# A change to a kernel

A Trainium2 kernel in Tile. Each change is traced through the code before it is run; then its result is given, and at the end why.

## The inputs

From the reference program:

~~~python
D_MODEL = 1024
BATCH = 1
SEQ = 256
DEPTH = 1
N_HEADS_A = 8
N_KV_HEADS_A = 2
HEAD_DIM_A = 64
IDX_HEADS = 8
IDX_DIM = 64
TOPK_MAX = 256
Q_BLOCK = 128
CONV_CH = 512
CONV_WIDTH = 31
N_MEM = 256
MEM_HEADS = 4
MEM_HEAD_DIM = 128
N_BRANCHES = 3
N_GROUPS = 4
EXPERTS_PER_GROUP = 8
N_EXPERTS = N_GROUPS * EXPERTS_PER_GROUP
TOP_K_INNER = 2
D_FF_EXPERT = 256
ROPE_THETA = 10000.0
EPS = 1e-6
SPLIT_SIZES = (
    N_HEADS_A * HEAD_DIM_A,
    N_KV_HEADS_A * HEAD_DIM_A,
    N_KV_HEADS_A * HEAD_DIM_A,
    IDX_HEADS * IDX_DIM,
    IDX_DIM,
    IDX_HEADS,
    2 * CONV_CH,
    MEM_HEADS * MEM_HEAD_DIM,
    N_BRANCHES * D_MODEL,
)
IN_COLS = sum(SPLIT_SIZES)
DEPTH_2 = 2
HEAD_DIM = 64
MIX_WIDTH = D_MODEL
ATT_Q_HEADS = (MIX_WIDTH // 2) // HEAD_DIM
ATT_KV_HEADS = 2
ATT_GROUP = ATT_Q_HEADS // ATT_KV_HEADS
ATT_WIDTH = ATT_Q_HEADS * HEAD_DIM
ATT_KV_WIDTH = ATT_KV_HEADS * HEAD_DIM
WINDOW = 128
BLOCK = 128
RWKV_HEADS = (MIX_WIDTH // 4) // HEAD_DIM
N_MOD = 9
def setup_inputs(seed=0):
    out = dict(first_inputs(seed))
    for name, value in second_inputs(seed + 1).items():
        if name != "x":
            out[name + "_2"] = value
    return out
def setup_inputs(seed=0):
    import zlib
    import numpy as np
    out = dict(_drawn_inputs(seed))
    spreads = {}
    factors = {'b_gate': 8.0,
     'ln_b': 4.933,
     'g_mem': 3.443,
     'g_qm': 8.0,
     'g_km': 3.572,
     'b_re': 8.0,
     'att_q_gain_2': 7.604,
     'att_k_gain_2': 7.569,
     'att_sinks_2': 12.271,
     'rwkv_w_w2_2': 8.0,
     'rwkv_a0_2': 3.63,
     'rwkv_a_w2_2': 4.054,
     'rwkv_k_k_2': 2.67,
     'rwkv_gn_w_2': 3.482,
     'rwkv_gn_b_2': 21.868}
    for name, (base, spread) in spreads.items():
        noise = np.random.default_rng([zlib.crc32(name.encode()), seed]).standard_normal(out[name].shape)
        drawn = base * np.exp(spread * noise) if base else spread * noise
        out[name] = __import__('jax').numpy.asarray(drawn.astype(out[name].dtype))
    for name, factor in factors.items():
        out[name] = (out[name] * factor).astype(out[name].dtype)
    return out
~~~

## The kernel

This version passes the check below. Parts that the changes do not touch are left out, as marked.

~~~python
import math
from contextlib import ExitStack, contextmanager
import numpy as np
import concourse.bacc as bacc
import concourse.bass as bass
import concourse.tile as tile
from concourse import mybir
from concourse.bass_utils import run_bass_kernel_spmd
F32 = mybir.dt.float32
F32R = mybir.dt.float32r
I32 = mybir.dt.int32
AF = mybir.ActivationFunctionType
ALU = mybir.AluOpType
AX = mybir.AxisListType
PSUM = bass.MemoryType.PSUM
P = 128
D = 1024
KT = D // P
S = 256
NT = S // P
DFF = 2816
FT = DFF // P
EPS = 1e-6
GN_EPS = 64e-5
NEG = -1e30
GONE = -3e38
CAP = 32
CHUNK = 2048
BEHIND = 2000
MEM_SCALE = 128 ** -0.5
def _offsets(spec):
    off, at = {}, 0
    for name, n in spec:
        off[name] = (at, n)
        at += n
    return off, at
PV_SPEC = [("g_mix", 8), ("g_mem", 8), ("g_ffn", 8), ("b_gate", 24), ("conv_w", 124), ("conv_b", 4),
           ("ln_g", 4), ("ln_b", 4), ("b_r", 1), ("c", 8)]
for _l in range(2):
    PV_SPEC += [(f"b_ada{_l}", 72), (f"g_ffn1{_l}", 8), (f"g_mix{_l}", 8), (f"g_ffn2{_l}", 8),
                (f"conv_w{_l}", 6), (f"mu{_l}", 8), (f"a0{_l}", 2), (f"k_k{_l}", 2), (f"k_a{_l}", 2),
                (f"r_k{_l}", 2), (f"gn_w{_l}", 2), (f"gn_b{_l}", 2)]
PV_OFF, PV_N = _offsets(PV_SPEC)
BV_SPEC = [("g_qa", 64), ("g_k3", 192), ("g_qm", 128), ("g_km", 128)]
for _l in range(2):
    BV_SPEC += [(f"sinks{_l}", 8), (f"q_gain{_l}", 64), (f"k_gain{_l}", 64)]
BV_OFF, BV_N = _offsets(BV_SPEC)
CS_SPEC = [("ident", 128), ("ones", 128), ("rope", 256), ("bias", 512), ("tri", 256), ("blk", 128),
           ("iota", 32)]
CS_OFF, CS_N = _offsets(CS_SPEC)
def _constants():
    c = np.zeros((P, CS_N), np.float32)
    def put(name, a):
        o, n = CS_OFF[name]
        c[:, o : o + n] = np.asarray(a, np.float32).reshape(P, n)
    p = np.arange(P)
    put("ident", np.eye(P))
    put("ones", np.ones((P, P)))
    inv = np.float32(10000.0) ** (-np.arange(32, dtype=np.float32) / np.float32(32))
    ang = np.arange(S, dtype=np.float32)[:, None] * inv[None, :].astype(np.float32)
    cs, sn = np.cos(ang), np.sin(ang)
    rope = np.concatenate([cs, cs, -sn, sn], axis=1).reshape(NT, P, 128).transpose(1, 0, 2)
    put("rope", rope)
    causal = np.where(p[None, :] <= p[:, None], 0.0, NEG)
    prev = np.where(p[None, :] > p[:, None], 0.0, NEG)
    put("bias", np.concatenate([np.zeros((P, P)), causal, prev, causal], axis=1))
    strict = (p[:, None] < p[None, :]).astype(np.float32)
    incl = (p[:, None] <= p[None, :]).astype(np.float32)
    put("tri", np.concatenate([strict, incl], axis=1))
    put("blk", (p[:, None] // 64 == p[None, :] // 64))
    put("iota", np.broadcast_to(np.arange(32), (P, 32)))
    return c
def _level_masks():
    p = np.arange(P)
    lv = []
    for l in range(7):
        s, t = p[:, None] >> l, p[None, :] >> l
        lv.append(((s >> 1) == (t >> 1)) & (s % 2 == 0) & (t % 2 == 1))
    return np.concatenate(lv, axis=1).astype(np.float32)
class Stream:
    def __init__(self, K, name):
        self.K, self.ap, self.at, self.live = K, K.aps[name], 0, None
    def raw(self):
        n = self.ap.shape[-1]
        t = self.K.wraw.tile([P, CHUNK], F32, tag="w", name=f"w{self.K.uid()}")
        self.K.nc.sync.dma_start(t[:, :n], self.ap[self.at])
        self.at += 1
        return t
    def split(self):
        n = self.ap.shape[-1]
        w = self.raw()
        out = []
        half = n // 2
        self.K.fill(1)
        for i in range(2):
            out.append(self.K.split(w[:, i * half : (i + 1) * half], half))
        return out
    def tiles(self):
        while True:
            for hi, lo in self.split():
                for j in range(hi.shape[-1] // P):
                    yield hi[:, j * P : (j + 1) * P], lo[:, j * P : (j + 1) * P]
class Kern:
    def __init__(self, ctx, tc, aps):
        self.ctx, self.tc, self.nc, self.aps = ctx, tc, tc.nc, aps
        self.n = 0
        self.filler = None
        self.px, self.bank = "", "pb"
        self.bufs = {"sq": 2, "nt": 2, "adap": 1, "pa": 2, "pb": 2}
        nc = self.nc
        pool = lambda name, bufs, **k: ctx.enter_context(tc.tile_pool(name=name, bufs=bufs, **k))
        self.const = pool("const", 1)
        self.wraw = pool("wraw", 5)
        self.wsp = pool("wsp", 3)
        self.xp = pool("xp", 1)
        self.hp = pool("hp", 2)
        self.small = pool("small", 3)
        self.pmm = pool("pmm", 3, space=PSUM)
        self.paux = pool("paux", 4, space=PSUM)
        cs = self.const.tile([P, CS_N], F32, name="cs")
        pv = self.const.tile([P, PV_N], F32, name="pv")
        bv = self.const.tile([P, BV_N], F32, name="bv")
        nc.scalar.dma_start(cs, aps["cs"])
        nc.scalar.dma_start(pv, aps["pv"])
        nc.scalar.dma_start(bv, aps["bv"])
        self.cs_t, self.pv_t, self.bv_t = cs, pv, bv
        self.ident = self.C("ident")
        self.ones = self.C("ones")
        self.mhalf = self.const.tile([P, 8], F32, name="mhalf")
        nc.gpsimd.memset(self.mhalf, -0.5)
    def uid(self):
        self.n += 1
        return self.n
    def C(self, name):
        o, n = CS_OFF[name]
        return self.cs_t[:, o : o + n]
    def PV(self, name):
        o, n = PV_OFF[name]
        return self.pv_t[:, o : o + n]
    def BV(self, name):
        o, n = BV_OFF[name]
        return self.bv_t[:, o : o + n]
    @contextmanager
    def on(self, name, bank):
        old = self.px, self.bank
        self.px, self.bank = name, bank
        yield
        self.px, self.bank = old
    def T(self, pool, shape, tag, dt=F32):
        if tag in ("g1", "g2", "b4", "ca", "cyt", "cy") or pool is self.small:
            tag = self.px + tag
        kw = {"bufs": self.bufs[tag]} if tag in self.bufs else {}
        return pool.tile(shape, dt, tag=tag, name=f"{tag}{self.uid()}", **kw)
    def S(self, n, tag="sm"):
        return self.T(self.small, [P, n], f"{tag}{n}")
    def mm(self):
        return self.T(self.pmm, [P, 512], "mm")
    def aux(self):
        return self.T(self.paux, [P, 512], self.bank)
    def split(self, w, n):
        hi = self.T(self.wsp, [P, CHUNK // 2], "wh", F32R)
        lo = self.T(self.wsp, [P, CHUNK // 2], "wl", F32R)
        self.nc.scalar.activation(hi[:, :n], w, AF.Copy)
        self.nc.vector.tensor_sub(lo[:, :n], w, hi[:, :n].bitcast(F32))
        return hi[:, :n], lo[:, :n]
    def mm3(self, out, a, b, start, stop):
        nc = self.nc
        nc.tensor.matmul(out, a[0], b[0], start=start, stop=False)
        nc.tensor.matmul(out, a[0], b[1], start=False, stop=False)
        nc.tensor.matmul(out, a[1], b[0], start=False, stop=stop)
    def X(self):
        hi, lo = self.T(self.xp, [P, KT, S], "xh", F32R), self.T(self.xp, [P, KT, S], "xl", F32R)
        return [hi[:, k, :] for k in range(KT)], [lo[:, k, :] for k in range(KT)], (hi, lo)
    def fm(self, tiles, n, kts, X, consume, lead=False):
        for i in range(0, n, 2):
            if lead and i == 0:
                ps = [self.mm()[:, :S], self.mm()[:, :S]]
                ws = [next(tiles) for _ in range(2 * kts)]
                order = [(j, kt) for kt in range(kts) for j in range(2)]
            else:
                both = self.mm()
                ps = [both[:, :S], both[:, S:]]
                ws = None
                order = [(j, kt) for j in range(2) for kt in range(kts)]
            for j, kt in order:
                w = ws[j * kts + kt] if ws else next(tiles)
                self.mm3(ps[j], w, (X[0][kt], X[1][kt]), kt == 0, kt == kts - 1)
            consume(i, ps)
    def tm(self, stream, n, X, nchunk=2):
        ps = [self.mm()[:, :n] for _ in range(NT)]
        kt = 0
        for c in range(nchunk):
            for hi, lo in stream.split():
                for j in range(KT // nchunk // 2):
                    for tt in range(NT):
                        s = slice(tt * P, tt * P + P)
                        self.mm3(ps[tt], (X[0][kt][:, s], X[1][kt][:, s]),
                                 (hi[:, j * n : (j + 1) * n], lo[:, j * n : (j + 1) * n]), kt == 0, kt == KT - 1)
                    kt += 1
        return ps
    def rstd(self, ssq, n, scale, eps):
        t = self.S(n)
        r = self.S(n)
        self.nc.vector.tensor_scalar(t, ssq, scale, eps, op0=ALU.mult, op1=ALU.add)
        self.nc.gpsimd.tensor_tensor(r, t, self.mhalf[:, :n], op=ALU.pow)
        return r
    def tok_bc(self, r):
        ps = self.aux()[:, :S]
        for tt in range(NT):
            self.nc.tensor.matmul(ps[:, tt * P : tt * P + P], r[:, tt : tt + 1].to_broadcast([P, P]), self.ident,
                                  start=True, stop=True)
        return ps
    def rms_stats(self, src, kts, scale, eps):
        ssq = [self.aux()[:, :1], self.mm()[:, :1]]
        for kt in range(kts):
# ... lines 216 to 226 left out
    def norm(self, src, g, sh, X):
        nc = self.nc
        r = self.rms_stats(src, KT, 1.0 / D, EPS)
        for kt in range(KT):
            t = self.T(self.xp, [P, S], "nt")
            nc.vector.scalar_tensor_tensor(t, src[:, kt, :], g[:, kt : kt + 1], r, op0=ALU.mult, op1=ALU.mult)
            hi, lo = X[0][kt], X[1][kt]
            if sh is None:
                nc.scalar.activation(hi, t, AF.Copy)
                nc.vector.tensor_sub(lo, t, hi.bitcast(F32))
            else:
                s = sh[:, kt : kt + 1]
                nc.scalar.activation(hi, t, AF.Identity, bias=s, scale=1.0)
                nc.vector.scalar_tensor_tensor(lo, t, s, hi.bitcast(F32), op0=ALU.add, op1=ALU.subtract)
    def hilo(self, ps, hi, lo):
        self.nc.scalar.activation(hi, ps, AF.Copy)
        self.nc.vector.tensor_sub(lo, ps, hi.bitcast(F32))
    def rope_tables(self, pool, gain, heads, tag):
# ... lines 245 to 247 left out
        rope = self.C("rope").rearrange("p (t a b) -> p t a b", t=NT, a=4)
# ... lines 249 to 257 left out
        return cg, sg
    def rope(self, pool, src, cos, sin, heads, out):
        nc = self.nc
        t = self.T(pool, [P, heads, 64], "g2" if heads > 4 else "g1")
        nc.vector.tensor_tensor(out, src, cos, op=ALU.mult)
        nc.vector.tensor_tensor(t[:, :, 0:32], src[:, :, 32:64], sin[:, :, 0:32], op=ALU.mult)
        nc.vector.tensor_tensor(t[:, :, 32:64], src[:, :, 0:32], sin[:, :, 32:64], op=ALU.mult)
        nc.vector.tensor_add(out, out, t)
    def head_rms(self, pool, ps, heads, hd, out):
        nc = self.nc
        n = heads * hd
        sq = self.T(pool, [P, n], "g2")
        nc.scalar.activation(sq, ps, AF.Square)
        ssq = self.S(heads)
        nc.vector.reduce_sum(ssq, sq.rearrange("p (h d) -> p h d", h=heads), axis=AX.X)
        r = self.rstd(ssq, heads, 1.0 / hd, EPS)
        nc.vector.tensor_tensor(out, ps.rearrange("p (h d) -> p h d", h=heads),
                                r.unsqueeze(2).to_broadcast([P, heads, hd]), op=ALU.mult)
    def tposes(self, srcs):
        ps = self.aux()
        for i, s in enumerate(srcs):
            self.nc.tensor.transpose(ps[:, i * P : i * P + P], s, self.ident)
        return ps
    def attention(self, pool, qT, kb, vtok, bias, sink, out_hi, out_lo):
        nc = self.nc
        for tt in range(NT):
# ... lines 284 to 286 left out
            for t in range(4):
                ps = self.aux()[:, : 2 * nk].rearrange("p (a b) -> p a b", a=2)
                nc.tensor.matmul(ps, qT[:, t, tt * P : tt * P + P], kb[:, :, :nk], start=True, stop=True)
                s = self.T(pool, [P, 2, nk], "g2")
                nc.vector.scalar_tensor_tensor(s, ps, 0.125, bias[tt].unsqueeze(1).to_broadcast([P, 2, nk]),
                                               op0=ALU.mult, op1=ALU.add)
                mx = self.S(2, "mx")
# ... lines 294 to 300 left out
                for a in range(2):
                    nc.scalar.activation(s[:, a, :], s[:, a, :], AF.Exp, bias=nmx[:, a : a + 1], scale=1.0,
                                         accum_out=sm[:, a : a + 1])
                if sink is not None:
# ... lines 305 to 309 left out
                nc.vector.reciprocal(rc, sm)
                nc.gpsimd.tensor_tensor(s, s, rc.unsqueeze(2).to_broadcast([P, 2, nk]), op=ALU.mult)
                tp = self.tposes([s[:, a, kt * P : kt * P + P] for kt in range(nkt) for a in range(2)])
                tp = tp.rearrange("p (k a b) -> p k a b", k=2, a=2)
                for kt in range(nkt):
                    nc.scalar.copy(pT[kt][:, :, t, :], tp[:, kt])
            po = self.aux()
            for kv in range(2):
                for kt in range(nkt):
                    nc.tensor.matmul(po[kv * 64 : kv * 64 + 64, :], vtok[:, kt, kv * 64 : kv * 64 + 64],
                                     pT[kt][:, kv].rearrange("p t q -> p (t q)"), start=kt == 0, stop=kt == nkt - 1)
            sl = slice(tt * P, tt * P + P)
            self.hilo(po.rearrange("p (t q) -> p t q", t=4), out_hi[:, :, sl], out_lo[:, :, sl])
    def block1(self):
        nc, aps = self.nc, self.aps
        with ExitStack() as es:
            self.bufs.update(dg1=3, dg2=3, db4=3, mg2=2, mb4=4, cg1=3, o8=4)
            sc = es.enter_context(self.tc.tile_pool(name="b1", bufs=1))
            o8 = lambda dt=F32: self.T(sc, [P, 2, 4, S], "o8", dt)
            xT = self.T(self.hp, [P, KT, S], "h")
            nc.sync.dma_start(xT, aps["xT"])
            X = self.X()
            self.norm(xT, self.PV("g_mix"), None, X)
            mT = self.T(self.wraw, [P, KT, S], "w")
            nc.sync.dma_start(mT, aps["mT"])
            with self.on("c", "pb"):
                u = self.conv_glu(sc, X)
                y = self.conv_taps(u, self.T(self.hp, [P, KT, S], "h")[:, :4, :])
            with self.on("m", "pb"):
                hi, lo = (o8(F32R).rearrange("p a k s -> p (a k) s") for _ in range(2))
                M = [hi[:, k, :] for k in range(KT)], [lo[:, k, :] for k in range(KT)]
                with self.on("", "pb"):
                    self.norm(mT, self.PV("g_mem"), None, M)
            with self.on("d", "pa"):
                qiT, qaT, kba, kbi, va, wi = self.dsa_in(sc, X)
                oa = o8(F32R)
                bias = self.dsa_index(sc, qiT, kbi, wi)
                self.attention(sc, qaT, kba, va, bias, None, oa[:, 0], oa[:, 1])
            with self.on("m", "pb"):
                kmT, vm = self.memory_kv(sc, M)
                qmT = self.memory_q(sc, X)
            with self.on("c", "pb"):
                ob = o8(F32R)
                self.conv_norm(sc, y, ob)
            with self.on("m", "pb"):
                om = o8(F32R)
                self.memory_attention(sc, kmT, vm, qmT, om)
            bg = self.half_vec(self.PV("b_gate"), 24)
            acc = self.T(self.hp, [P, KT, S], "h")
            gm = o8().rearrange("p a k s -> p (a k) s")
            gs, bs = Stream(self, "w_gt").tiles(), Stream(self, "w_br").tiles()
            def gate(b, dst):
                def f(i, ps):
                    for j in range(2):
                        col = b * KT + i + j
                        nc.scalar.activation(dst(i + j), ps[j], AF.Tanh, bias=bg[:, col : col + 1], scale=0.5)
                return f
            def mult(g, ps):
                nc.vector.scalar_tensor_tensor(g, g, 1.0, ps, op0=ALU.add, op1=ALU.mult)
            def branch_b(i, ps):
                for j in range(2):
                    mult(acc[:, i + j, :], ps[j])
            def branch_m(i, ps):
                for j in range(2):
                    mult(gm[:, i + j, :], ps[j])
                    nc.gpsimd.tensor_tensor(acc[:, i + j, :], acc[:, i + j, :], gm[:, i + j, :], op=ALU.add)
            self.fm(gs, KT, KT, X, gate(1, lambda n: acc[:, n, :]))
            self.fm(gs, KT, KT, X, gate(2, lambda n: gm[:, n, :]))
            self.fm(bs, KT, 4, self.rows(ob), branch_b)
            self.fm(bs, KT, 4, self.rows(om), branch_m)
            for p in range(0, KT, 2):
                th = [self.T(self.xp, [P, S], "nt") for _ in range(2)]
                def branch_a(i, ps):
                    for j in range(2):
                        mult(th[j], ps[j])
                        nc.vector.tensor_add(acc[:, p + j, :], acc[:, p + j, :], th[j])
                self.fm(gs, 2, KT, X, lambda i, ps: gate(0, lambda n: th[n % 2])(p, ps))
                self.fm(bs, 2, 4, self.rows(oa), branch_a)
            M = self.X()
            for n in range(KT):
                self.hilo(acc[:, n, :], M[0][n], M[1][n])
            def resid(i, ps):
                for j in range(2):
                    h = xT[:, i + j, :]
                    nc.vector.scalar_tensor_tensor(h, ps[j], 0.5, h, op0=ALU.mult, op1=ALU.add)
            self.fm(Stream(self, "w_o").tiles(), KT, KT, M, resid)
            return xT
    def dsa_in(self, sc, X):
        nc = self.nc
        ka, sa = self.rope_tables(sc, self.BV("g_k3"), 3, "k3")
        qa_c, qa_s = self.rope_tables(sc, self.BV("g_qa"), 1, "qa")
        rope = self.C("rope").rearrange("p (t a b) -> p t a b", t=NT, a=2)
        kba = self.T(sc, [P, 2, S], "kba")
        kbi = self.T(sc, [P, 2, S], "kbi")
        nc.gpsimd.memset(kba, 0.0)
        nc.gpsimd.memset(kbi, 0.0)
        va = self.T(sc, [P, NT, P], "va")
        wi = self.T(sc, [P, NT, 8], "wi")
        ps = self.tm(Stream(self, "w_ka"), 328, X)
        for tt in range(NT):
            sl = slice(tt * P, tt * P + P)
# ... lines 411 to 414 left out
            kr = self.T(sc, [P, 4, 64], "g1")
            self.rope(sc, kn, ka[:, tt], sa[:, tt], 3, kr[:, 0:3, :])
            nc.vector.tensor_copy(kr[:, 3, :], kr[:, 2, :])
            krf = kr.rearrange("p h d -> p (h d)")
# ... lines 419 to 422 left out
        def heads_q(stream, norm):
            ps = self.tm(stream, 512, X)
            qT = self.T(sc, [P, 4, S], "b4")
            for tt in range(NT):
                qr = self.T(sc, [P, 8, 64], "g2")
                if norm:
                    qn = self.T(sc, [P, 8, 64], "g2")
                    self.head_rms(sc, ps[tt], 8, 64, qn)
                    c = qa_c[:, tt].to_broadcast([P, 8, 64])
                    s = qa_s[:, tt].to_broadcast([P, 8, 64])
                else:
                    qn = ps[tt].rearrange("p (h d) -> p h d", h=8)
                    c = rope[:, tt, 0:1].to_broadcast([P, 8, 64])
# ... lines 436 to 447 left out
        bias = []
# ... lines 449 to 471 left out
    def half_vec(self, v, n):
        t = self.T(self.small, [P, n], f"hv{n}")
        self.nc.vector.tensor_scalar_mul(t, v, 0.5)
        return t
    def rows(self, o):
        return [o[:, 0, k, :] for k in range(4)], [o[:, 1, k, :] for k in range(4)]
    def mem_heads(self, sc, ps, tt, out, gain):
        nc = self.nc
        n = self.T(sc, [P, 4, P], "g2")
        self.head_rms(sc, ps, 4, P, n)
        if gain is not None:
            nc.gpsimd.tensor_tensor(n, n, gain.unsqueeze(1).to_broadcast([P, 4, P]), op=ALU.mult)
        tp = self.tposes([n[:, h, :] for h in range(4)])
        nc.scalar.copy(out[:, :, tt * P : tt * P + P], tp.rearrange("p (h q) -> p h q", h=4))
    def memory_kv(self, sc, M):
        nc = self.nc
        gg = self.T(self.xp, [P, P], "nt")
        nc.gpsimd.tensor_tensor(gg, self.BV("g_qm"), self.BV("g_km"), op=ALU.mult)
        kT = self.T(sc, [P, 4, S], "b4")
        vt = self.T(sc, [P, NT, 512], "b4")
        ps = self.tm(Stream(self, "w_km"), 512, M)
        for tt in range(NT):
            self.mem_heads(sc, ps[tt], tt, kT, gg)
        ps = self.tm(Stream(self, "w_vm"), 512, M)
        for tt in range(NT):
            nc.scalar.copy(vt[:, tt, :], ps[tt])
        return kT, vt
    def memory_q(self, sc, X):
        ps = self.tm(Stream(self, "w_qm"), 512, X)
        qT = self.T(sc, [P, 4, S], "b4")
        for tt in range(NT):
            self.mem_heads(sc, ps[tt], tt, qT, None)
        return qT
    def memory_attention(self, sc, kT, vt, qT, o):
        nc = self.nc
        sca = MEM_SCALE
        for h2 in range(2):
            pT = self.T(sc, [P, 2, NT, S], "b4")
            for tt in range(NT):
                ps = self.aux().rearrange("p (a b) -> p a b", a=2)
                for a in range(2):
                    h = 2 * h2 + a
                    nc.tensor.matmul(ps[:, a, :], qT[:, h, tt * P : tt * P + P], kT[:, h, :], start=True, stop=True)
                mx, sm, rc = self.S(2, "mx"), self.S(2, "es"), self.S(2, "rc")
                nc.vector.reduce_max(mx, ps, axis=AX.X)
                nc.vector.tensor_scalar_mul(mx, mx, -sca)
                s = self.T(sc, [P, 2, S], "g2")
                for a in range(2):
                    nc.scalar.activation(s[:, a, :], ps[:, a, :], AF.Exp, bias=mx[:, a : a + 1], scale=sca,
                                         accum_out=sm[:, a : a + 1])
                nc.vector.reciprocal(rc, sm)
                nc.gpsimd.tensor_tensor(s, s, rc.unsqueeze(2).to_broadcast([P, 2, S]), op=ALU.mult)
                tp = self.tposes([s[:, a, kt * P : kt * P + P] for a in range(2) for kt in range(NT)])
                nc.scalar.copy(pT[:, :, :, tt * P : tt * P + P], tp.rearrange("p (a k q) -> p a k q", a=2, k=NT))
            po = self.aux().rearrange("p (a q) -> p a q", a=2)
            for a in range(2):
                h = 2 * h2 + a
                for kt in range(NT):
                    nc.tensor.matmul(po[:, a, :], vt[:, kt, h * P : h * P + P], pT[:, a, kt, :],
                                     start=kt == 0, stop=kt == NT - 1)
            self.hilo(po, o[:, 0, 2 * h2 : 2 * h2 + 2, :], o[:, 1, 2 * h2 : 2 * h2 + 2, :])
    def conv_glu(self, sc, X):
        nc = self.nc
        pad = 30
        u = self.T(sc, [P, 4, pad + S], "cu")
        nc.gpsimd.memset(u[:, :, :pad], 0.0)
        def glu(i, ps):
            t = self.T(sc, [P, S], "g1")
            nc.scalar.activation(t, ps[1], AF.Tanh, scale=0.5)
            nc.vector.scalar_tensor_tensor(u[:, i // 2, pad:], t, 1.0, ps[0], op0=ALU.add, op1=ALU.mult)
        self.fm(Stream(self, "w_cv").tiles(), 8, KT, X, glu, lead=True)
        return u
    def conv_taps(self, u, y):
        nc = self.nc
        cw = self.PV("conv_w").rearrange("p (c j) -> p c j", c=4)
        for c in range(4):
            acc = y[:, c, :]
            nc.vector.tensor_scalar(acc, u[:, c, 0:S], cw[:, c, 0:1], None, op0=ALU.mult)
            for j in range(1, 31):
                nc.vector.scalar_tensor_tensor(acc, u[:, c, j : j + S], cw[:, c, j : j + 1], acc,
                                               op0=ALU.mult, op1=ALU.add)
            nc.vector.tensor_scalar(acc, acc, 0.5, self.PV("conv_b")[:, c : c + 1], op0=ALU.mult, op1=ALU.add)
        return y
    def conv_norm(self, sc, y, o):
        nc = self.nc
        mean = self.aux()[:, :S]
        for c in range(4):
            nc.tensor.matmul(mean, self.ones, y[:, c, :], start=c == 0, stop=c == 3)
        mb = self.T(sc, [P, S], "g1")
        nc.scalar.activation(mb, mean, AF.Copy, scale=1.0 / 512)
        nc.vector.tensor_sub(y, y, mb.unsqueeze(1).to_broadcast([P, 4, S]))
        r = self.rms_stats(y, 4, 1.0 / 512, EPS)
        hg = self.half_vec(self.PV("ln_g"), 4)
        hb = self.half_vec(self.PV("ln_b"), 4)
        for c in range(4):
            z = self.T(sc, [P, S], "g1")
            t = self.T(sc, [P, S], "g1")
            nc.vector.scalar_tensor_tensor(z, y[:, c, :], hg[:, c : c + 1], r, op0=ALU.mult, op1=ALU.mult)
            nc.scalar.activation(t, z, AF.Tanh, bias=hb[:, c : c + 1], scale=1.0)
            nc.gpsimd.tensor_scalar(z, z, hb[:, c : c + 1], None, op0=ALU.add)
            nc.vector.scalar_tensor_tensor(z, t, 1.0, z, op0=ALU.add, op1=ALU.mult)
            self.hilo(z, o[:, 0, c, :], o[:, 1, c, :])
    def moe(self, h):
        nc, aps = self.nc, self.aps
        up, dn = Stream(self, "w_up"), Stream(self, "w_dn")
        with ExitStack() as es:
            self.bufs.update(g1=5)
            sc = es.enter_context(self.tc.tile_pool(name="moe", bufs=1))
            x = self.T(self.hp, [P, KT, S], "h")
            wr = self.T(sc, [P, KT, 36], "wr")
            nc.scalar.dma_start(wr, aps["w_r"].rearrange("p (k n) -> p k n", k=KT))
            i32 = self.C("iota")
            i32x = self.T(sc, [P, 32], "i32x")
            nc.vector.tensor_scalar_mul(i32x, i32, float(CAP))
            iota = self.T(sc, [P, 32, CAP], "iota")
            nc.gpsimd.tensor_tensor(iota, i32x.unsqueeze(2).to_broadcast([P, 32, CAP]),
                                    i32.unsqueeze(1).to_broadcast([P, 32, CAP]), op=ALU.add)
            iota = iota.rearrange("p a b -> p (a b)")
            r = self.rms_stats(h, KT, 1.0 / D, EPS)
            g = self.PV("g_ffn")
            for kt in range(KT):
                nc.vector.scalar_tensor_tensor(x[:, kt, :], h[:, kt, :], g[:, kt : kt + 1], r, op0=ALU.mult, op1=ALU.mult)
# ... lines 594 to 596 left out
            lf = self.T(sc, [P, S], "g1")
            nc.scalar.activation(lf[:36, :], ps, AF.Identity, bias=self.PV("b_r")[:36, :], scale=1.0)
            ps = self.aux()[:, :72].rearrange("p (t n) -> p t n", t=NT)
            for tt in range(NT):
                nc.tensor.transpose(ps[:, tt, :], lf[:36, tt * P : tt * P + P], self.ident[:36, :36])
            L = self.T(sc, [P, NT, 36], "L")
            nc.vector.tensor_copy(L, ps)
            def W(name, *shape):
                return self.T(sc, [P, NT, *shape], name)
            def bc(v, n):
                return v.unsqueeze(2).to_broadcast([P, NT, n])
            def first(v, n, tag):
                mx, eq, mn, oh = W(tag + "m", 1)[:, :, 0], W(tag + "e", n), W(tag + "n", 1)[:, :, 0], W(tag + "o", n)
                nc.vector.reduce_max(mx, v, axis=AX.X)
                nc.vector.tensor_tensor(eq, v, bc(mx, n), op=ALU.is_equal)
                nc.vector.scalar_tensor_tensor(eq, eq, -100.0, i32[:, :n].unsqueeze(1).to_broadcast([P, NT, n]),
                                               op0=ALU.mult, op1=ALU.add)
                nc.vector.tensor_reduce(mn, eq, axis=AX.X, op=ALU.min)
                nc.vector.tensor_tensor(oh, eq, bc(mn, n), op=ALU.is_equal)
                return mx, oh
# ... lines 617 to 681 left out
            G = self.T(sc, [P, NT, 32 * CAP], "G", F32R)
            CW = self.T(sc, [P, NT, 32 * CAP], "CW")
            CT = self.T(sc, [P, 8, S], "CT")
# ... lines 685 to 739 left out
    def moe_dense(self, sc, h, x, scr, M1, M2, w1, w2):
        nc, aps = self.nc, self.aps
        wc = self.T(sc, [P, NT, 32], "wc")
        for tt in range(NT):
            nc.vector.tensor_scalar(wc[:, tt, :], M1[:, tt, :], w1[:, tt : tt + 1], None, op0=ALU.mult)
            nc.vector.scalar_tensor_tensor(wc[:, tt, :], M2[:, tt, :], w2[:, tt : tt + 1], wc[:, tt, :],
                                           op0=ALU.mult, op1=ALU.add)
        acc = self.T(self.xp, [P, NT, D], "xh")
        nc.vector.memset(acc, 0.0)
        for e in range(32):
            g, j = divmod(e, 4)
            c = slice(j * 512, j * 512 + 512)
            for kt in range(KT):
                nc.sync.dma_start(scr[kt][:, :512], aps["w_up"][g * 8 + kt, :, c])
            for q in range(4):
                nc.sync.dma_start(scr[q][:, 512:], aps["w_dn"][g * 4 + q, :, c])
            hid = self.T(sc, [P, 2, S], "dh")
            for i in range(2):
# ... lines 758 to 764 left out
            for tt in range(NT):
                for nb in range(2):
                    ps = self.mm()
                    for kt in range(2):
                        nc.tensor.matmul(ps, hid[:, kt, tt * P : tt * P + P], scr[2 * kt + nb][:, 512:], start=kt == 0, stop=kt == 1)
                    a = acc[:, tt, nb * 512 : nb * 512 + 512]
                    nc.vector.scalar_tensor_tensor(a, ps, wc[:, tt, e : e + 1], a, op0=ALU.mult, op1=ALU.add)
        for tt in range(NT):
            for q in range(2):
                tp = self.tposes([acc[:, tt, (4 * q + j) * P : (4 * q + j + 1) * P] for j in range(4)])
                hv = h[:, 4 * q : 4 * q + 4, tt * P : tt * P + P]
                nc.vector.tensor_add(hv, hv, tp.rearrange("p (j q) -> p j q", j=4))
    def ada_start(self):
        nc = self.nc
        c = self.PV("c")
        t = self.S(8, "ca")
        nc.scalar.activation(t, c, AF.Tanh, scale=0.5)
        nc.vector.scalar_tensor_tensor(t, t, 1.0, c, op0=ALU.add, op1=ALU.mult)
        nc.vector.tensor_scalar_mul(t, t, 0.5)
        self.cact = self.const.tile([P, KT, 32], F32, name="cact")
        nc.vector.tensor_copy(self.cact, t.unsqueeze(2).to_broadcast([P, KT, 32]))
        self.mod, self.ada_s = [], []
        for l in range(2):
            self.mod.append(self.const.tile([P, 72], F32, name=f"mod{l}"))
            self.ada_s.append(Stream(self, f"w_ada{l}"))
    def fill(self, n):
        for _ in range(n):
            if self.filler is not None and next(self.filler, None) is None:
                self.filler = None
    def ada_steps(self, l, pool=None):
        halves = self.ada_halves(l, pool)
        for unit in range(5):
            yield from self.ada(l, unit, halves)
    def ada_halves(self, l, pool):
        st = self.ada_s[l]
        while True:
            if pool is None:
                w = st.raw()
            for i in range(2):
                if pool is None:
                    yield w[:, i * D : i * D + D]
                else:
                    t = self.T(pool, [P, D], "aw")
                    self.nc.sync.dma_start(t, st.ap[st.at][:, i * D : i * D + D])
                    yield t
            if pool is not None:
                st.at += 1
    def ada(self, l, unit, halves):
        nc = self.nc
        n = 256 if unit == 4 else 512
        per = D // n
        ps = self.T(self.paux, [P, 512], "adap")[:, :n]
# ... lines 817 to 826 left out
        nq = n // P
        with self.on("ada", "adap"):
            tp = self.tposes([sb[:, q * P : q * P + P] for q in range(nq)])
        dst = slice(unit * 16, unit * 16 + 4 * nq)
        src = tp[:, : nq * P].rearrange("p (q j r) -> p j q r", q=nq, j=4)[:, :, :, 0]
        nc.vector.tensor_tensor(self.mod[l][:, dst].rearrange("p (j q) -> p j q", j=4), src,
                                self.PV(f"b_ada{l}")[:, dst].rearrange("p (j q) -> p j q", j=4), op=ALU.add)
        yield True
    def M(self, l, i):
        return self.mod[l][:, 8 * i : 8 * i + 8]
    def gain(self, l, g, i):
        t = self.S(8, "gsc")
        self.nc.vector.scalar_tensor_tensor(t, self.M(l, i), 1.0, self.PV(g), op0=ALU.add, op1=ALU.mult)
        return t
    def ffn(self, l, h, f):
        nc = self.nc
        base = 0 if f == 1 else 6
        with ExitStack() as es:
            self.bufs.update(g1=6)
            sc = es.enter_context(self.tc.tile_pool(name=f"ffn{l}{f}", bufs=1))
            X = self.X()
# ... lines 848 to 852 left out
            def act(i, ps):
                n = i // 2
                s, u = self.T(sc, [P, S], "g1"), self.T(sc, [P, S], "g1")
                nc.scalar.activation(s, ps[0], AF.Silu)
                nc.vector.tensor_mul(u, s, ps[1])
                self.hilo(u, hh[:, n, :], hl[:, n, :])
            self.fm(Stream(self, f"w_f{f}i{l}").tiles(), 2 * FT, KT, X, act, lead=True)
            def resid(i, ps):
                for j in range(2):
                    v = h[:, i + j, :]
                    nc.vector.scalar_tensor_tensor(v, ps[j], gt[:, i + j : i + j + 1], v, op0=ALU.mult, op1=ALU.add)
            H = [hh[:, k, :] for k in range(FT)], [hl[:, k, :] for k in range(FT)]
            self.fm(Stream(self, f"w_f{f}o{l}").tiles(), KT, FT, H, resid)
    def mixer(self, l, h):
        nc, aps = self.nc, self.aps
        with ExitStack() as es:
            self.bufs.update(g1=4, g2=3, rg1=4, rg2=13, rb4=4, ag2=2, ab4=3, cg1=3, rp=2)
            sc = es.enter_context(self.tc.tile_pool(name=f"mix{l}", bufs=1))
            X = self.X()
# ... lines 872 to 879 left out
            def shift(i, ps):
                p = self.T(sc, [P, 2, S + 1], "rp")
                nc.gpsimd.memset(p[:, :, 0:1], 0.0)
                for j in range(2):
                    n = i + j
                    nc.scalar.copy(p[:, j, 1:], ps[j])
                    d = self.T(sc, [P, S], "g1")
                    nc.vector.tensor_sub(d, p[:, j, 0:S], p[:, j, 1:])
                    nc.vector.scalar_tensor_tensor(sh[i // 2][:, j, :], d, mu[:, n : n + 1], p[:, j, 1:],
                                                   op0=ALU.mult, op1=ALU.add)
            self.fm(Stream(self, f"w_mr{l}").tiles(), 8, KT, X, shift, lead=True)
            Y = self.X()
# ... lines 892 to 924 left out
            def conv_in(i, ps):
                if i < 4:
                    c = self.T(sc, [P, S], "g1")
                    nc.scalar.copy(c, ps[0])
                    nc.vector.tensor_mul(u[:, i // 2, 2:], c, ps[1])
                else:
                    for j in range(2):
                        b = self.T(sc, [P, S], f"cb{j}")
                        nc.scalar.copy(b, ps[j])
                        cg.append(b)
# ... lines 935 to 946 left out
            def resid(i, ps):
                for j in range(2):
                    v = h[:, i + j, :]
                    nc.vector.scalar_tensor_tensor(v, ps[j], gt[:, i + j : i + j + 1], v, op0=ALU.mult, op1=ALU.add)
# ... lines 951 to 953 left out
    def rwkv(self, l, sc, sh, mixw, Y):
        nc = self.nc
        V = lambda name: self.PV(f"{name}{l}")
# ... lines 957 to 962 left out
        nc.scalar.activation(gd, gd, AF.Tanh, scale=0.5)
# ... lines 964 to 969 left out
        nc.scalar.activation(ld, ld, AF.Tanh, scale=0.5)
# ... lines 971 to 978 left out
                nc.tensor.matmul(ps, ld[:, tt, i * P : i * P + P], self.C("tri"), start=True, stop=True)
# ... lines 980 to 985 left out
        at = t2()
        gate = t2()
# ... lines 988 to 997 left out
        blk = self.C("blk")
# ... lines 999 to 1040 left out
        tri = self.C("tri").rearrange("p (z t) -> p z t", z=2)
        s0 = self.T(sc, [P, 2, P], "s0")
        nc.gpsimd.memset(s0, 0.0)
        AB, AK = [], []
# ... lines 1045 to 1055 left out
        YT = self.rwkv_inverse(sc, AB, lvl)
# ... lines 1057 to 1115 left out
    def rwkv_inverse(self, sc, AB, lvl):
# ... lines 1117 to 1119 left out
        for tt in range(NT):
            yt = self.T(sc, [P, 4, P], "g2")
            y = self.T(sc, [P, 4, P], "g2")
            n = self.T(sc, [P, 4, P], "g2")
            nc.vector.tensor_tensor(n, AB[tt][:, :, 0, :], lvl[:, 0:1, :].to_broadcast([P, 4, P]), op=ALU.mult)
            nc.vector.tensor_sub(yt, ident4, n)
            tp = self.tposes([yt[:, h, :] for h in range(4)])
            nc.scalar.copy(y, tp.rearrange("p (h t) -> p h t", h=4))
            YT.append(yt)
            Yv.append(y)
        for lv in range(1, 7):
            for tt in range(NT):
                y, yt = Yv[tt], YT[tt]
                n = self.T(sc, [P, 4, P], "g2")
                nc.gpsimd.tensor_tensor(n, AB[tt][:, :, 0, :], lvl[:, lv : lv + 1, :].to_broadcast([P, 4, P]), op=ALU.mult)
                ps = self.aux()
                for h in range(4):
# ... lines 1137 to 1149 left out
def _tiles(w, order):
    return [w[:, n * P : (n + 1) * P].reshape(-1, P, P) for n in order]
def _pairs(w, order=None):
    t = _tiles(w, range(w.shape[1] // P) if order is None else order)
    return [x for n in t for x in n]
def _chunks(tiles):
    a = np.stack(tiles).reshape(-1, CHUNK // P, P, P)
    return np.ascontiguousarray(a.transpose(0, 2, 1, 3)).reshape(-1, P, CHUNK)
def _tokmajor(w, nchunk=2):
    k, n = w.shape
    a = w.reshape(nchunk, k // P // nchunk, P, n).transpose(0, 2, 1, 3)
    return np.ascontiguousarray(a).reshape(nchunk, P, -1)
def _heads(w):
    return w.reshape(w.shape[0], 2, 4, 64).transpose(0, 2, 1, 3).reshape(w.shape[0], 512)
def _headrows(w):
    return w.reshape(2, 4, 64, w.shape[1]).transpose(1, 0, 2, 3).reshape(512, w.shape[1])
def _feat(v):
    return np.asarray(v).reshape(-1, P).T
def _layout(inp):
    i = {k: np.asarray(v) for k, v in inp.items()}
    out = {"cs": _constants()}
    pv = np.zeros((P, PV_N), np.float32)
    bv = np.zeros((P, BV_N), np.float32)
    def put(a, off, name, v):
        o, n = off[name]
        a[: v.shape[0], o : o + n] = v
    def pvec(name, v):
        put(pv, PV_OFF, name, _feat(v))
    def bvec(name, v):
        put(bv, BV_OFF, name, np.broadcast_to(np.asarray(v).reshape(1, -1), (P, np.asarray(v).size)))
    for name in ("g_mix", "g_mem", "g_ffn", "b_gate", "conv_b", "ln_g", "ln_b"):
        pvec(name, i[name][0])
    cw = i["conv_w"][0].reshape(31, 4, P).transpose(2, 1, 0).reshape(P, 124)
    put(pv, PV_OFF, "conv_w", cw)
    put(pv, PV_OFF, "b_r", np.concatenate([i["b_rg"][0], i["b_re"][0]])[:, None])
    pvec("c", i["c_2"][0])
    bvec("g_qa", i["g_qa"][0])
    bvec("g_k3", np.concatenate([i["g_ka"][0], i["g_ka"][0], i["g_idx_k"][0]]))
    bvec("g_qm", i["g_qm"][0])
    bvec("g_km", i["g_km"][0])
    for l in range(2):
        for a, b in (("b_ada", "b_ada_2"), ("g_ffn1", "g_ffn1_2"), ("g_mix", "g_mix_2"), ("g_ffn2", "g_ffn2_2"),
                     ("a0", "rwkv_a0_2"), ("k_k", "rwkv_k_k_2"), ("k_a", "rwkv_k_a_2"),
                     ("gn_w", "rwkv_gn_w_2"), ("gn_b", "rwkv_gn_b_2")):
            pvec(f"{a}{l}", i[b][l])
        pvec(f"r_k{l}", i["rwkv_r_k_2"][l].reshape(-1))
        pvec(f"mu{l}", i["rwkv_mu_2"][l])
        put(pv, PV_OFF, f"conv_w{l}", i["conv_w_2"][l].reshape(3, 2, P).transpose(2, 1, 0).reshape(P, 6))
        bvec(f"sinks{l}", i["att_sinks_2"][l])
        bvec(f"q_gain{l}", i["att_q_gain_2"][l])
        bvec(f"k_gain{l}", i["att_k_gain_2"][l])
    out["pv"], out["bv"] = pv, bv
    out["xT"] = np.ascontiguousarray(i["x"][0].T.reshape(KT, P, S).transpose(1, 0, 2))
    out["mT"] = np.ascontiguousarray(i["mem"][0].T.reshape(KT, P, S).transpose(1, 0, 2))
    w = i["w_in"][0]
    qa, ka, va, qi, ki, wi, cv, qm, gt = np.split(w, np.cumsum([512, 128, 128, 512, 64, 8, 1024, 512]), axis=1)
# ... lines 1206 to 1222 left out
    for l in range(2):
        a = i["w_ada_2"][l]
        full = a[:, :8192].reshape(KT, P, 4, CHUNK).transpose(2, 0, 1, 3).reshape(32, P, CHUNK)
        half = a[:, 8192:].reshape(4, 2, P, D).transpose(0, 2, 1, 3).reshape(4, P, CHUNK)
        out[f"w_ada{l}"] = np.ascontiguousarray(np.concatenate([full, half]))
        order = [j for n in range(FT) for j in (n, FT + n)]
        for f in (1, 2):
# ... lines 1230 to 1232 left out
        at, rw, cv = np.split(m, [768, 1792], axis=1)
        out[f"w_mr{l}"] = _chunks(_pairs(rw))
        out[f"w_mq{l}"] = _tokmajor(_heads(at[:, :512]))
        out[f"w_mk{l}"] = _tokmajor(at[:, 512:])
        out[f"w_mc{l}"] = _chunks(_pairs(cv, [2, 4, 3, 5, 0, 1]))
        mo = i["w_mix_out_2"][l]
        out[f"w_mo{l}"] = _chunks(_pairs(np.concatenate([mo[768:], _headrows(mo[:512])])) + _pairs(mo[512:768]))
        mw = np.zeros((P, 1920), np.float32)
        mw[:64, :256] = i["rwkv_w_w2_2"][l]
        mw[64:, 256:512] = i["rwkv_a_w2_2"][l]
        mw[:, 512:768] = i["rwkv_g_w2_2"][l]
        mw[:, 768:1024] = np.broadcast_to(i["rwkv_w0_2"][l][None, :], (P, 256))
        mw[:, 1024:] = _level_masks()
        out[f"mixw{l}"] = mw
    return out
def _program(ctx, tc, aps, out):
    K = Kern(ctx, tc, aps)
    nc = tc.nc
    K.ada_start()
    K.filler = K.ada_steps(0)
    h = K.block1()
    K.fill(100)
    K.filler = None
    K.moe(h)
    with tc.tile_pool(name="aw", bufs=2) as aw:
        with tc.high_priority(-BEHIND):
            for _ in K.ada_steps(1, aw):
                pass
        K.ffn(0, h, 1)
        K.mixer(0, h)
        K.ffn(0, h, 2)
    K.ffn(1, h, 1)
    K.mixer(1, h)
    K.ffn(1, h, 2)
    nc.sync.dma_start(out, h)
def kernel(**inputs):
    arrays = _layout(inputs)
    nc = bacc.Bacc("TRN2", target_bir_lowering=False, num_devices=1)
    aps = {}
    for name, a in arrays.items():
        aps[name] = nc.dram_tensor(f"in_{name}", a.shape, F32, kind="ExternalInput").ap()
    out = nc.dram_tensor("out", (P, KT, S), F32, kind="ExternalOutput").ap()
    with tile.TileContext(nc) as tc:
        with ExitStack() as ctx:
            _program(ctx, tc, aps, out)
    r = run_bass_kernel_spmd(nc, [{f"in_{k}": v for k, v in arrays.items()}], core_ids=[0])
    y = r.results[0]["out"]
    return np.ascontiguousarray(y.transpose(1, 0, 2).reshape(D, S).T).reshape(1, S, D)
~~~

## The check

Each version is built for the chip and then run in the instruction-level simulator with its race detector on. The run must end, and the outputs must be finite and agree with the reference within bounds. A version can fail by a data race, a semaphore race, a deadlock, NaN or inf, wrong values, a read of memory that it has not written, or a refusal by the build. The simulator fills memory that was never written with NaN and refuses most reads of bytes that still belong to an earlier tile. Tile gives a tile its slot at its first write; tiles of one tag take their slots in the order in which the code first writes them, while other ready work may be reordered; a deadlock over slots is found when the kernel is built.

## Change 1, to the kernel above

~~~diff
--- before.py
+++ after.py
@@ -27,6 +27,8 @@
 CAP = 32
 CHUNK = 2048
 BEHIND = 2000
+TAPS = 1000
+AP = (0, 2)
 MEM_SCALE = 128 ** -0.5
 def _offsets(spec):
     off, at = {}, 0
@@ -34,7 +36,7 @@
         off[name] = (at, n)
         at += n
     return off, at
-PV_SPEC = [("g_mix", 8), ("g_mem", 8), ("g_ffn", 8), ("b_gate", 24), ("conv_w", 124), ("conv_b", 4),
+PV_SPEC = [("ident", 128), ("ones", 128), ("g_mix", 8), ("g_mem", 8), ("g_ffn", 8), ("b_gate", 24), ("conv_w", 124), ("conv_b", 4),
            ("ln_g", 4), ("ln_b", 4), ("b_r", 1), ("c", 8)]
 for _l in range(2):
     PV_SPEC += [(f"b_ada{_l}", 72), (f"g_ffn1{_l}", 8), (f"g_mix{_l}", 8), (f"g_ffn2{_l}", 8),
@@ -45,7 +47,7 @@
 for _l in range(2):
     BV_SPEC += [(f"sinks{_l}", 8), (f"q_gain{_l}", 64), (f"k_gain{_l}", 64)]
 BV_OFF, BV_N = _offsets(BV_SPEC)
-CS_SPEC = [("ident", 128), ("ones", 128), ("rope", 256), ("bias", 512), ("tri", 256), ("blk", 128),
+CS_SPEC = [("rope", 256), ("bias", 512), ("tri", 256), ("blk", 128),
            ("iota", 32)]
 CS_OFF, CS_N = _offsets(CS_SPEC)
 def _constants():
@@ -54,8 +56,6 @@
         o, n = CS_OFF[name]
         c[:, o : o + n] = np.asarray(a, np.float32).reshape(P, n)
     p = np.arange(P)
-    put("ident", np.eye(P))
-    put("ones", np.ones((P, P)))
     inv = np.float32(10000.0) ** (-np.arange(32, dtype=np.float32) / np.float32(32))
     ang = np.arange(S, dtype=np.float32)[:, None] * inv[None, :].astype(np.float32)
     cs, sn = np.cos(ang), np.sin(ang)
@@ -120,12 +120,14 @@
         cs = self.const.tile([P, CS_N], F32, name="cs")
         pv = self.const.tile([P, PV_N], F32, name="pv")
         bv = self.const.tile([P, BV_N], F32, name="bv")
+        nc.scalar.dma_start(pv, aps["pv"])
         nc.scalar.dma_start(cs, aps["cs"])
-        nc.scalar.dma_start(pv, aps["pv"])
         nc.scalar.dma_start(bv, aps["bv"])
         self.cs_t, self.pv_t, self.bv_t = cs, pv, bv
-        self.ident = self.C("ident")
-        self.ones = self.C("ones")
+        self.ident = self.PV("ident")
+        self.ones = self.PV("ones")
+        self.mod = [self.const.tile([P, 72], F32, name=f"mod{l}") for l in range(2)]
+        self.ada_s = [Stream(self, f"w_ada{l}") for l in range(2)]
         self.mhalf = self.const.tile([P, 8], F32, name="mhalf")
         nc.gpsimd.memset(self.mhalf, -0.5)
     def uid(self):
@@ -323,18 +325,21 @@
     def block1(self):
         nc, aps = self.nc, self.aps
         with ExitStack() as es:
-            self.bufs.update(dg1=3, dg2=3, db4=3, mg2=2, mb4=4, cg1=3, o8=4)
+            self.bufs.update(dg1=3, dg2=3, db4=3, mg2=2, mb4=4, cg1=2, o8=4)
             sc = es.enter_context(self.tc.tile_pool(name="b1", bufs=1))
             o8 = lambda dt=F32: self.T(sc, [P, 2, 4, S], "o8", dt)
             xT = self.T(self.hp, [P, KT, S], "h")
-            nc.sync.dma_start(xT, aps["xT"])
+            for q in range(2):
+                nc.sync.dma_start(xT[:, 4 * q : 4 * q + 4, :], aps["xT"][:, 4 * q : 4 * q + 4, :])
             X = self.X()
             self.norm(xT, self.PV("g_mix"), None, X)
-            mT = self.T(self.wraw, [P, KT, S], "w")
-            nc.sync.dma_start(mT, aps["mT"])
+            self.ada_start()
             with self.on("c", "pb"):
                 u = self.conv_glu(sc, X)
-                y = self.conv_taps(u, self.T(self.hp, [P, KT, S], "h")[:, :4, :])
+                mT = self.T(self.wraw, [P, KT, S], "w")
+                nc.sync.dma_start(mT, aps["mT"])
+                with self.tc.high_priority(-TAPS):
+                    y = self.conv_taps(sc, u, self.T(self.hp, [P, KT, S], "h")[:, :4, :])
             with self.on("m", "pb"):
                 hi, lo = (o8(F32R).rearrange("p a k s -> p (a k) s") for _ in range(2))
                 M = [hi[:, k, :] for k in range(KT)], [lo[:, k, :] for k in range(KT)]
@@ -355,8 +360,8 @@
                 om = o8(F32R)
                 self.memory_attention(sc, kmT, vm, qmT, om)
             bg = self.half_vec(self.PV("b_gate"), 24)
+            gm = o8().rearrange("p a k s -> p (a k) s")
             acc = self.T(self.hp, [P, KT, S], "h")
-            gm = o8().rearrange("p a k s -> p (a k) s")
             gs, bs = Stream(self, "w_gt").tiles(), Stream(self, "w_br").tiles()
             def gate(b, dst):
                 def f(i, ps):
@@ -368,13 +373,13 @@
                 nc.vector.scalar_tensor_tensor(g, g, 1.0, ps, op0=ALU.add, op1=ALU.mult)
             def branch_b(i, ps):
                 for j in range(2):
-                    mult(acc[:, i + j, :], ps[j])
+                    mult(gm[:, i + j, :], ps[j])
             def branch_m(i, ps):
                 for j in range(2):
-                    mult(gm[:, i + j, :], ps[j])
+                    mult(acc[:, i + j, :], ps[j])
                     nc.gpsimd.tensor_tensor(acc[:, i + j, :], acc[:, i + j, :], gm[:, i + j, :], op=ALU.add)
-            self.fm(gs, KT, KT, X, gate(1, lambda n: acc[:, n, :]))
-            self.fm(gs, KT, KT, X, gate(2, lambda n: gm[:, n, :]))
+            self.fm(gs, KT, KT, X, gate(1, lambda n: gm[:, n, :]))
+            self.fm(gs, KT, KT, X, gate(2, lambda n: acc[:, n, :]))
             self.fm(bs, KT, 4, self.rows(ob), branch_b)
             self.fm(bs, KT, 4, self.rows(om), branch_m)
             for p in range(0, KT, 2):
@@ -536,24 +541,32 @@
         u = self.T(sc, [P, 4, pad + S], "cu")
         nc.gpsimd.memset(u[:, :, :pad], 0.0)
         def glu(i, ps):
-            t = self.T(sc, [P, S], "g1")
+            t = self.T(self.xp, [P, S], "nt")
             nc.scalar.activation(t, ps[1], AF.Tanh, scale=0.5)
             nc.vector.scalar_tensor_tensor(u[:, i // 2, pad:], t, 1.0, ps[0], op0=ALU.add, op1=ALU.mult)
         self.fm(Stream(self, "w_cv").tiles(), 8, KT, X, glu, lead=True)
         return u
-    def conv_taps(self, u, y):
+    def conv_taps(self, sc, u, y):
         nc = self.nc
         cw = self.PV("conv_w").rearrange("p (c j) -> p c j", c=4)
         for c in range(4):
             acc = y[:, c, :]
-            nc.vector.tensor_scalar(acc, u[:, c, 0:S], cw[:, c, 0:1], None, op0=ALU.mult)
-            for j in range(1, 31):
-                nc.vector.scalar_tensor_tensor(acc, u[:, c, j : j + S], cw[:, c, j : j + 1], acc,
-                                               op0=ALU.mult, op1=ALU.add)
-            nc.vector.tensor_scalar(acc, acc, 0.5, self.PV("conv_b")[:, c : c + 1], op0=ALU.mult, op1=ALU.add)
+            if c in AP:
+                nc.gpsimd.tensor_tensor(acc, u[:, c, 0:S], cw[:, c, 0:1].to_broadcast([P, S]), op=ALU.mult)
+                for j in range(1, 31):
+                    t = self.T(sc, [P, S], "g1")
+                    nc.gpsimd.tensor_tensor(t, u[:, c, j : j + S], cw[:, c, j : j + 1].to_broadcast([P, S]), op=ALU.mult)
+                    nc.gpsimd.tensor_tensor(acc, acc, t, op=ALU.add)
+            else:
+                nc.vector.tensor_scalar(acc, u[:, c, 0:S], cw[:, c, 0:1], None, op0=ALU.mult)
+                for j in range(1, 31):
+                    nc.vector.scalar_tensor_tensor(acc, u[:, c, j : j + S], cw[:, c, j : j + 1], acc,
+                                                   op0=ALU.mult, op1=ALU.add)
         return y
     def conv_norm(self, sc, y, o):
         nc = self.nc
+        for c in range(4):
+            nc.vector.tensor_scalar(y[:, c, :], y[:, c, :], 0.5, self.PV("conv_b")[:, c : c + 1], op0=ALU.mult, op1=ALU.add)
         mean = self.aux()[:, :S]
         for c in range(4):
             nc.tensor.matmul(mean, self.ones, y[:, c, :], start=c == 0, stop=c == 3)
@@ -783,10 +796,7 @@
         nc.vector.tensor_scalar_mul(t, t, 0.5)
         self.cact = self.const.tile([P, KT, 32], F32, name="cact")
         nc.vector.tensor_copy(self.cact, t.unsqueeze(2).to_broadcast([P, KT, 32]))
-        self.mod, self.ada_s = [], []
-        for l in range(2):
-            self.mod.append(self.const.tile([P, 72], F32, name=f"mod{l}"))
-            self.ada_s.append(Stream(self, f"w_ada{l}"))
+        self.filler = self.ada_steps(0)
     def fill(self, n):
         for _ in range(n):
             if self.filler is not None and next(self.filler, None) is None:
@@ -1173,6 +1183,8 @@
     def put(a, off, name, v):
         o, n = off[name]
         a[: v.shape[0], o : o + n] = v
+    put(pv, PV_OFF, "ident", np.eye(P))
+    put(pv, PV_OFF, "ones", np.ones((P, P)))
     def pvec(name, v):
         put(pv, PV_OFF, name, _feat(v))
     def bvec(name, v):
@@ -1248,8 +1260,6 @@
 def _program(ctx, tc, aps, out):
     K = Kern(ctx, tc, aps)
     nc = tc.nc
-    K.ada_start()
-    K.filler = K.ada_steps(0)
     h = K.block1()
     K.fill(100)
     K.filler = None
~~~

### Trace

1. The diff, hunk by hunk.
 - Module names `TAPS`, `AP` are added.
 - `ident` and `ones` move from `CS_SPEC` to the head of `PV_SPEC`, and their two `put` lines leave `_constants`.
 - `Kern.__init__`: pv loads before cs; `self.ident`/`self.ones` come from PV; `self.mod` and `self.ada_s` are built here.
 - `block1`: `cg1` 3→2; xT loads in two halves; `ada_start` is called after the first norm; `mT` (tag `w`) moves behind `conv_glu`; taps run under `high_priority(-TAPS)`.
 - `gm` and `acc` swap roles in gates 1 and 2 and in `branch_b`/`branch_m`.
 - `glu`'s `t` moves from `cg1` to `xp` tag `nt`.
 - `conv_taps`: chunks 0 and 2 run on GpSimd with `cg1` temporaries; the 0.5/`conv_b` step moves to `conv_norm`.
 - `ada_start` loses the list building and gains the filler assignment; `_layout` fills ident and ones; `_program` loses two lines.

2. Constants. Who writes ident under its new name before use? `put(pv, PV_OFF, "ident", np.eye(P))` follows the nested `def put` and `pv = np.zeros(...)`, and fills `pv[:128, 0:128]`; ones fills 128:256. Later names shift through `_offsets`, and both `put` and `PV()` use that table. Widths: cs 1440→1184. For pv, the head is 8+8+8+24+124+4+4+4+1+8=193 and each layer is 72+24+6+8+12=122, so 437→693. The sum is unchanged, so SBUF neither gains nor loses. `nc.scalar.dma_start(pv, aps["pv"])` writes the whole tile before any `PV` read in the code. Every printed `C(...)` call names rope, tri, blk or iota; a `C("ident")` in a left-out line cannot be ruled out from the page. The new global `AP` hides no imported name in use, since `bass` is imported as a module.

3. Ada setup. `Stream(self, ...)` needs `K.aps`, set on the first line of `__init__`; `self.const` exists by then. `self.cact` is written in `ada_start`, and the filler is set on its last line. Could a `fill` come before that? `fill` tests `self.filler is not None`, and printed calls come only from `Stream.split`; the first split in `block1` is in `conv_glu`, after `ada_start`. `K.fill(100)` still stands before `K.moe` to drain any steps that remain, and `ada_steps(1, aw)` finds `ada_s[1]` and `mod[1]`. Part of `ada` is left out; its printed inputs all exist.

4. xT halves. q=0 writes `xT[:, 0:4, :]`, q=1 writes 4:8; both sides have shape [128,4,256]. All eight slices are covered before `norm`, and Tile tracks both writes.

5. Tag `w`, five slots. `mT` now first writes after the `w_cv` chunks. Can it pin a slot that its own release needs? Its readers are `norm(mT)`'s instructions, which need `nt`, `o8`, aux and mm slots but no later `w` tile. It therefore frees its slot independently, and at most one slot is held meanwhile. Size: 8×256 = 2048 = `CHUNK`, so the shape fits the tag.

6. Tag `nt`, two slots. The order of first writes is eight from `norm(xT)`, four from `glu`, eight from `norm(mT)`, `gg`, then two `th` per trip. `glu`'s `t` lives from Tanh to the one `scalar_tensor_tensor`. For i=0, t takes a slot when a norm tile is released; i=6 is the fourth. `norm(mT)`'s first `t` must follow the fourth glu tile, which depends only on `w_cv` and X. `gg` dies in `memory_kv`, before `th`, where both slots are wanted together. No cycle.

7. GpSimd taps. Is each operand legal? `u`, `cw`, `t`, `acc` are all SBUF; the Trainium skill's PSUM page bars GpSimd only from PSUM. `cw[:, c, 0:1].to_broadcast([P, S])` is [128,256] with step 0, the same kind of operand as `rc...to_broadcast` in the attention multiply. c=0, j=0: acc = u[0:256]·w0, written before any read. j=1: t = u[1:257]·w1, acc += t. j=15: u[15:271]. j=30: u[30:286], exactly the width 30+256. The first 30 columns come from the memset, the rest from `glu` for `i // 2` = 0..3. Chunks 1 and 3 keep the VectorE form. Any change in rounding would touch only low bits.

8. Tag `cg1`, two slots. Taps use 60 tiles: t1 in one slot, t2 in the other, t3 after the add reading t1. c=2 continues the same chain. In `conv_norm`: `mb` takes one, freed by the subtraction; z0 and t0 hold both; z1 waits for t0's last read, t1 for z0's `hilo`. At most two are needed together, so does two starve? z0 and t0 need no further `cg1` tile to finish: Tanh writes t from z, GpSimd adds `hb` to z, then VectorE combines, then `hilo` reads z and writes `ob`. Two suffice. `rms_stats` is partly left out; its printed lines show only PSUM tiles.

9. Delayed taps and other tags. Lower priority only puts the taps behind. `y` is the second `h` tile (xT, y, acc), with two slots. `acc` first writes in gate 2 and needs y released by `conv_norm`'s last z. `conv_norm` needs aux, mm, `cg1`, and `ob` only. Does an earlier mm user wait on `acc`? mm tiles before `conv_norm`'s are those of `memory_q`, consumed by head work; gate mm tiles come afterwards in code. Nothing `conv_norm` needs depends on gate 2.

10. Tag `o8`, four slots: hi, lo, oa, ob, om, gm. hi and lo are last read by `memory_kv`'s two `tm` calls. `om` must follow `ob`'s first write, which follows the taps; the taps wait for no `om`. om and gm take hi's and lo's slots. gm now first writes in gate 1, after om in code order. Tag `pb` has two slots: `mean` is freed by the Copy, leaving room for `rms_stats`'s aux tile, and `memory_attention` follows. The order has no loop.

11. Gate arithmetic. Gate 1 → gm, `branch_b`: gm=(tanh+1)·b from `rows(ob)`. Gate 2 → acc, `branch_m`: acc=(tanh+1)·m from `rows(om)`, then acc += gm with gm already complete for the same index. Previously acc held b and gm held m; the sum is the same. `branch_a` adds into acc unchanged. For i=0, 4 and 6 the indices i+j cover 0..7.

12. Bias step. Before: y·0.5+conv_b per chunk at the end of taps. Now the same four instructions open `conv_norm`, each in place on y before the `mean` matmul reads it, with no reader of y in between. Each runs once.

13. Weighing. The riskiest new access is the GpSimd chain with two `cg1` slots under lowered priority; it closes because `t` is consumed by the next line, `nc.gpsimd.tensor_tensor(acc, acc, t, op=ALU.add)`, and because no step it needs sits behind a later tile. The `nt` move and the `h`/`o8` swap also close. What remains is unseen use of `C("ident")` or `C("ones")`. The forecast is a pass.

Verdict before the run: it passes the check (chance of passing: 86 in 100).

### Result

The version passed the check.

## Why change 1 passed

A near version deadlocked:

~~~text
DeadlockException: Deadlock detected!
Tile rhv22700_16597 (needed by I-16598, InstTensorScalarPtr from kernel.py::479) is waiting for a slot of tag 'rhv2' of pool 'small' (bufs=3); all of that tag's slots are held by rhv21772_10453, rhv21773_10455, rhv22699_16595.
Tile dg1174_901 (needed by I-903, InstTensorTensor from kernel.py::265) is waiting for a slot of tag 'dg1' of pool 'b1' (bufs=2); all of that tag's slots are held by dg1168_890, dg1173_900.
Tile wh337_1502 (needed by I-1504, InstActivation from kernel.py::165) is waiting for a slot of tag 'wh' of pool 'wsp' (bufs=3); all of that tag's slots are held by wh329_1458, wh331_1462, wh335_1498.
[cut]
~~~

From that version to this one:

~~~diff
--- before.py
+++ after.py
@@ -326,5 +326,5 @@
         nc, aps = self.nc, self.aps
         with ExitStack() as es:
-            self.bufs.update(dg1=2, dg2=3, db4=3, mg2=2, mb4=4, cg1=2, tap=2, o8=4)
+            self.bufs.update(dg1=3, dg2=3, db4=3, mg2=2, mb4=4, cg1=2, o8=4)
             sc = es.enter_context(self.tc.tile_pool(name="b1", bufs=1))
             o8 = lambda dt=F32: self.T(sc, [P, 2, 4, S], "o8", dt)
@@ -542,5 +542,5 @@
         nc.gpsimd.memset(u[:, :, :pad], 0.0)
         def glu(i, ps):
-            t = self.T(sc, [P, S], "g1")
+            t = self.T(self.xp, [P, S], "nt")
             nc.scalar.activation(t, ps[1], AF.Tanh, scale=0.5)
             nc.vector.scalar_tensor_tensor(u[:, i // 2, pad:], t, 1.0, ps[0], op0=ALU.add, op1=ALU.mult)
@@ -553,8 +553,8 @@
             acc = y[:, c, :]
             if c in AP:
-                nc.scalar.activation(acc, u[:, c, 0:S], AF.Copy, scale=cw[:, c, 0:1])
+                nc.gpsimd.tensor_tensor(acc, u[:, c, 0:S], cw[:, c, 0:1].to_broadcast([P, S]), op=ALU.mult)
                 for j in range(1, 31):
-                    t = self.T(sc, [P, S], "tap")
-                    nc.scalar.activation(t, u[:, c, j : j + S], AF.Copy, scale=cw[:, c, j : j + 1])
+                    t = self.T(sc, [P, S], "g1")
+                    nc.gpsimd.tensor_tensor(t, u[:, c, j : j + S], cw[:, c, j : j + 1].to_broadcast([P, S]), op=ALU.mult)
                     nc.gpsimd.tensor_tensor(acc, acc, t, op=ALU.add)
             else:
@@ -563,8 +563,9 @@
                     nc.vector.scalar_tensor_tensor(acc, u[:, c, j : j + S], cw[:, c, j : j + 1], acc,
                                                    op0=ALU.mult, op1=ALU.add)
-            nc.vector.tensor_scalar(acc, acc, 0.5, self.PV("conv_b")[:, c : c + 1], op0=ALU.mult, op1=ALU.add)
         return y
     def conv_norm(self, sc, y, o):
         nc = self.nc
+        for c in range(4):
+            nc.vector.tensor_scalar(y[:, c, :], y[:, c, :], 0.5, self.PV("conv_b")[:, c : c + 1], op0=ALU.mult, op1=ALU.add)
         mean = self.aux()[:, :S]
         for c in range(4):
~~~

The spot that the message points to is the slot count of `g1` under the prefix `d`. In `dsa_in`, the line `self.rope(sc, kn, ka[:, tt], sa[:, tt], 3, kr[:, 0:3, :])` reads `kn` and writes `kr`. Inside `rope`, `t = self.T(pool, [P, heads, 64], "g2" if heads > 4 else "g1")` takes a third tile of the tag, because heads is 3. The first instruction of `rope` writes `kr`; the next writes `t` from `kn`, so `t` needs a slot while both others are held. Three slots are the least that works.

`dg1=3` gives them. The near version had `dg1=2`, and its message names `dg1174_901`, needed by I-903, an InstTensorTensor, waiting on `dg1168_890` and `dg1173_900`, likely `kn` and `kr`; the allocation of `kn` is not printed. I-903 itself reads the tile whose release it needs. The rule comes from the message and Tile's slot rule: a tile gets its slot at its first write.

The `wh` and `rhv2` waits are likely consequences. The starting kernel also has `dg1=3`, so change 1 edits that line (`cg1` 3 to 2) without altering this value. The build found that deadlock, so nothing reached a chip. Whether `dg1=3` alone cures the near version is not run.

The trace in hindsight. The forecast was right. Steps 8 and 9 carry it by closing `cg1` at two slots and the `h` order. The trace never tests `dg1`, the tag the near version broke.

Step 3, "printed calls come only from `Stream.split`": `K.fill(100)` in `_program` is another.

Step 9, "`conv_norm` needs aux, mm, `cg1`, and `ob` only": it also writes two `hv4` tiles in `small`, through two `half_vec` calls; three slots hold them.

Step 11, "For i=0, 4 and 6 the indices i+j cover 0..7": those give 0, 1, 4, 5, 6, 7; i=2 supplies 2 and 3.

Steps 3, 5 and 8 rest partly on left-out lines of `ada` and `rms_stats`. The pass settles the doubt over a hidden `C("ident")` on any executed path.

To carry over. When a change edits per-tag buffer counts, count for every tag on the edited line the tiles alive together across helper calls, including a helper's own temporary, such as the one in `rope` that shares the caller's tag.
